# A change to a kernel

A Trainium2 kernel in raw Bass. Each change is traced through the code before it is run; then its result is given, and at the end why.

## The inputs

From the reference program:

~~~python
D_MODEL = 1024
BATCH = 1
SEQ = 256
DEPTH = 2
HEAD_DIM = 64
BLOCK = 128
LRU_WIDTH = D_MODEL // 2
LRU_BLOCKS = 8
LRU_BLOCK = LRU_WIDTH // LRU_BLOCKS
CONV_WIDTH = 4
LRU_C = 8.0
FOX_HEADS = (D_MODEL // 2) // HEAD_DIM
DIL_HEADS = (D_MODEL // 2) // HEAD_DIM
DIL_PATTERN = ((128, 1), (512, 4), (2048, 16))
SWA_Q_HEADS = (D_MODEL // 2) // HEAD_DIM
SWA_KV_HEADS = 2
SWA_WINDOW = 128
MEM_LEN = 256
XA_HEADS = 4
XA_HEAD_DIM = D_MODEL // XA_HEADS
D_FF = 4 * D_MODEL
ROPE_THETA = 10000.0
EPS = 1e-6
N_EVEN = (DEPTH + 1) // 2
N_ODD = DEPTH // 2
FOX_W = FOX_HEADS * HEAD_DIM
DIL_W = DIL_HEADS * HEAD_DIM
SWA_QW = SWA_Q_HEADS * HEAD_DIM
SWA_KW = SWA_KV_HEADS * HEAD_DIM
AB_IN = 2 * LRU_WIDTH + 3 * FOX_W + FOX_HEADS
AB_MIX = LRU_WIDTH + FOX_W
CD_IN = 3 * DIL_W + SWA_QW + 2 * SWA_KW
CD_MIX = DIL_W + SWA_QW
DEPTH_2 = 1
GRID_W = 64
N_Q_HEADS = 8
N_KV_HEADS = 2
ATTN_WIDTH = N_Q_HEADS * HEAD_DIM
KV_WIDTH = N_KV_HEADS * HEAD_DIM
Q_BLOCK = 128
DN_HEADS = 8
def setup_inputs(seed=0):
    out = dict(first_inputs(seed))
    for name, value in second_inputs(seed + 1).items():
        if name != "x":
            out[name + "_2"] = value
    return out
def setup_inputs(seed=0):
    import zlib
    import numpy as np
    out = dict(_drawn_inputs(seed))
    spreads = {}
    factors = {'lru_b_a': 8.0,
     'lru_b_i': 3.425,
     'cd_sink': 8.0,
     'xa_norm': 3.073,
     'b_ada_2': 5.005,
     'norm1_w_2': 3.358,
     'q_norm_w_2': 8.0,
     'k_norm_w_2': 8.0,
     'dn_norm_w_2': 7.719,
     'norm2_w_2': 3.332}
    for name, (base, spread) in spreads.items():
        noise = np.random.default_rng([zlib.crc32(name.encode()), seed]).standard_normal(out[name].shape)
        drawn = base * np.exp(spread * noise) if base else spread * noise
        out[name] = __import__('jax').numpy.asarray(drawn.astype(out[name].dtype))
    for name, factor in factors.items():
        out[name] = (out[name] * factor).astype(out[name].dtype)
    return out
~~~

## The kernel

This version passes the check below. Parts that the changes do not touch are left out, as marked.

~~~python
import math
from contextlib import ExitStack
import numpy as np
import concourse.bass as bass
from concourse import mybir
F32 = mybir.dt.float32
ALU = mybir.AluOpType
ACT = mybir.ActivationFunctionType
AX = mybir.AxisListType
P = 128
S = 256
D = 1024
DC = D // P
TT = S // P
# ... lines 15 to 23 left out
SLOTS = 6
# ... lines 25 to 103 left out
    for layer in range(2):
# ... lines 105 to 133 left out
def program(nc, a, out, plan):
    ctx = ExitStack()
    with ctx:
        def sb(name, n):
            return ctx.enter_context(nc.sbuf_tensor(name, [P, n], F32))
        def sem(name):
            return ctx.enter_context(nc.semaphore(name))
# ... lines 141 to 143 left out
        arena, lru_w_, rtp = sb("arena", 13104), sb("lru_w", 1024), sb("root_pairs", 1024)
        more, rt, rs, sml = sb("more", 1280), sb("root", S), sb("rstd", S), sb("sml", 760)
        pb = ctx.enter_context(nc.psum_tensor("pb", [P, 8, 512], F32))
        def view(t, at, *shape):
            v = t[:, at:at + math.prod(shape)]
            if len(shape) == 2:
                return v.rearrange("p (a b) -> p a b", a=shape[0])
            if len(shape) == 3:
                return v.rearrange("p (a b c) -> p a b c", a=shape[0], b=shape[1])
            return v
# ... lines 154 to 164 left out
        qT, kT, vt, yT = (view(arena, 2048 * i, *((2, 1024) if i == 2 else (DC, S))) for i in range(4))
        pr2, pr, pT = view(arena, 8192, 4, 2, S), view(arena, 9216, 2, 2, S), view(arena, 10240, 2, 512)
        sq, epsm = view(arena, 8192, DC, S), view(more, 1152, P)
        up, uc = view(side, 0, 4, 259), view(side, 1040, 4, S)
        gt = view(arena, 6144, 4, S)
        lru_w = view(lru_w_, 0, 8, P)
        l_r, l_i, l_a = view(side, 0, 4, S), view(arena, 8192, 4, S), view(arena, 9216, 4, S)
        l_g = view(lru_w_, 0, 4, S)
        fz = [arena[0:8, 1024 + S * i:1024 + S * (i + 1)] for i in range(4)]
        fy = [arena[0:8, 3072 + S * i:3072 + S * (i + 1)] for i in range(4)]
        cc = view(arena, 3072 + 3 * S, S)
        zr, ra, rb = view(arena, 6144, 14, S), view(arena, 9728, 2, S), view(arena, 10240, 2, S)
        hid, hrelu = view(arena, 0, FC, S), view(arena, 10240, 2, 512)
# ... lines 178 to 183 stand in the diff
        tA, tB = view(arena, 7168, 4, S), view(arena, 8192, 4, S)
        cth, dzt = view(arena, 5120, 4, S), view(more, 0, 4, S)
        gq, gk, gv = view(side, 0, 4, S), view(arena, 3072, 2, S), view(arena, 3584, 2, P)
        ra2, rb2 = view(arena, 4096, 2, S), view(arena, 4608, 2, S)
        gaT, d_o = view(side, 1024, 4, S), view(side, 0, 4, S)
        ktok, vtok = view(arena, 9216, 2, 512), view(arena, 10240, 2, 512)
        sqk, gsq, gksq = view(arena, 7168, DC, S), view(lru_w_, 0, 4, S), view(rtp, 0, 2, S)
        s_A, s_L, s_R, s_tmp = arena[:, 7168:8192], arena[:, 8192:9216], arena[:, 11312:12336], arena[:, 3840:4096]
        s_RT = s_A
        Tc, T64 = view(arena, 12336, 16, NB), view(arena, 5120, 16, 2 * NB)
        Xc, X6c = view(rtp, 0, 16, NB), view(lru_w_, 0, 16, 2 * NB)
        d_qg, d_kg = view(cons, LATE, 8, P), view(cons, LATE + 1024, 8, P)
        d_kd, d_S = view(arena, 4096, 2, 8, HD), view(arena, 11312, 2, 8, HD)
        d_vf, d_vs, d_v2 = view(more, 0, 2, 8, HD), view(arena, 7168, 2, 8, HD), view(arena, 8192, 2, 8, HD)
        osq = view(arena, 8192, 4, S)
        dnT = view(arena, 3072, 4, S)
        h2t, xe = (lru_w_, rtp), (view(hTt, 0, 4, 512), view(arena, 8192, 4, 512))
        rw = [more[0:NE, S * i:S * (i + 1)] for i in range(4)]
        Ph, Pq = view(arena, 10240, 2, 512), view(side, 1024, 2, 2 * P)
        tg, hg = view(side, 0, 2, S), view(side, 512, 2, S)
        hgT, yq, PGq = view(side, 1536, 2, 2, P), view(arena, 11264, 2, S), view(arena, 11776, 2, S)
# ... lines 205 to 218 left out
        top8, warm, eps2, gg, spare = small(8), small(1), small(1), small(8), small(4)
        units = [(a["w_dense"][u], *size) for u, size in enumerate(plan[0])]
        ada_units = plan[1]
        GATES_AT = plan[2]
# ... lines 223 to 225 left out
        slot_of = [u % SLOTS for u in range(GATES_AT)] + [R0, R1, R0, R1, R0, R1, LSLOT, R0]
        d_LT, d_AT, d_TT = (view(ring, i * UNIT, 2, 16, P) for i in (LSLOT, ASLOT, TSLOT))
        def last_in(slot, u):
            before = [v for v in range(u) if slot_of[v] == slot]
            return before[-1] if before else None
        def slot_at(i):
            return (ring, i * UNIT) if i < SLOTS else ((arena, 4096), (arena, 0))[i - SLOTS]
        def slot_ap(u):
            w, nr, ncol = units[u]
            t, at = slot_at(slot_of[u])
            if u >= NDENSE:
                return t[:, at:at + UNIT]
            return t[:, at:at + (nr // P) * ncol].rearrange("p (c n) -> p c n", n=ncol)
        ESLOT = [ASLOT, TSLOT, SLOTS, R1, SLOTS + 1, LSLOT, R0, GSLOT]
        for e in range(NE):
            for j in range(NU):
                units.append((a["w_experts"][NU * e + j], D, 512))
                slot_of.append(ESLOT[(NU * e + j) % len(ESLOT)])
        nth = [slot_of[:u + 1].count(slot_of[u]) for u in range(len(units))]
        sga, sgd = view(ring, GSLOT * UNIT, DC, S), view(ring, GSLOT * UNIT + DC * S, DC, S)
        loaded = [sem(f"slot_loaded{i}") for i in range(SLOTS + 2)]
        filled = [sem(f"bank_filled{i}") for i in range(8)]
        freed = [sem(f"bank_freed{i}") for i in range(8)]
# ... lines 249 to 254 stand in the diff
        mn_ready = sem("mem_normed")
        pads, uc_ready, gin_ready, gth_ready = sem("pads_zeroed"), sem("u_convolved"), sem("gelu_inner"), sem("gelu_tanh")
        hb_ready, ly_ready, la_ready = sem("half_biases"), sem("lru_exponent"), sem("lru_decay")
        lw_ready, lx_ready, lru_out = sem("lru_ratio"), sem("lru_root"), sem("lru_out")
        sp_abs, sp_exp, f_ready = sem("softplus_abs"), sem("softplus_exp"), sem("forget_cumulated")
        rot_ready = sem("rotated")
        mx_ready, p_ready, pn_ready, pt_ready = sem("row_max"), sem("probs_raw"), sem("probs_scaled"), sem("probs_turned")
        hid_ready = sem("mlp_squared")
        c_tanh, c_ready, ada_ready = sem("c_tanh"), sem("c_silu"), sem("modulation_rows_summed")
        cin_ready, cv_ready, cvt_ready, cvs_ready = sem("conv_in"), sem("convolved"), sem("conv_tanh"), sem("conv_silu")
        l2_sq, l2_ready = sem("head_squares"), sem("head_normed")
        ba_th, g_ready, gc_ready, gx_ready = sem("beta_tanh"), sem("log_decay"), sem("cumulated"), sem("decay_rate")
        dd_ready, dec_ready, er_ready = sem("decay_diff"), sem("decay_exp"), sem("decay_row_exp")
        kg_ready, kd_ready, ekd_ready, ekx_ready = sem("decayed_kq"), sem("decayed_k_rows"), sem("tile_decay"), sem("tile_exp")
        dn_ready, dzt_ready = sem("delta_gated"), sem("dz_tanh")
        mg_ready = sem("merged")
        rt_mx, rt_e, aff_ready = sem("router_max"), sem("router_exp"), sem("affinity")
        sel_ready, P_ready, PG_ready = sem("selection"), sem("one_hot"), sem("one_hot_gated")
        eth_ready, eg_ready, hg_ready = sem("expert_tanh"), sem("expert_gate"), sem("expert_hidden")
        fin_out = sem("result_chunks")
        dve_step, act_step = sem("dve_step"), sem("act_step")
        blocks_out, blocks_in, inv_out = sem("blocks_stored"), sem("blocks_loaded"), sem("inverses_stored")
        tc_in, tt_in, t64_in = sem("small_inverses_loaded"), sem("diagonals_loaded"), sem("wide_inverses_loaded")
        one_ready, tt_zero, t64_zero, solved = sem("identity"), sem("diagonals_zeroed"), sem("wide_zeroed"), sem("solved")
        inv_ready, s_zero = sem("head_roots_inverted"), sem("states_zeroed")
        blk_d, inv_d, invT_d = (nc.dram_tensor(name, (P, NB * NB), F32).ap() for name in ("blocks", "inverses", "inverses_turned"))
        block = ctx.enter_context(nc.Block())
        fillings = {}
        marks = [0] * 8
        taken = [0] * 8
        unit_read = {}
        STAGES = [("fox", 8), ("xa0", 4), ("dil", 8), ("swa", 8), ("xa1", 4), ("gqa", 8)]
        HEADS = dict(STAGES)
        FIRST_HEAD = {}
        for _s, _h in STAGES:
            FIRST_HEAD[_s] = sum(HEADS[s] for s in FIRST_HEAD)
        CAUSAL = {"fox": "m_fox", "dil": "m_dil", "swa": "m_swa"}
        FOX = [("fox", p) for p in range(4)]
        CD = [(stage, p) for stage in ("dil", "swa") for p in range(4)]
        WIDE = ("xa0", "xa1")
        FINISHED = (0, 1, 2, 3, 6, 7, 4, 5)
# ... lines 296 to 302 stand in the diff
        SUMMED = ("mem", "xa0", "mlp0", "cd", "xa1", "mlp1", "final")
        FOLDED = ("mlp0", "cd", "mlp1")
        def raw(k):
            return (lru_w_, rtp)[k // 4][:, S * (k % 4):S * (k % 4) + S]
        PAIRS = [gq[:, 0:2, :], gq[:, 2:4, :], gk]
        QROOT, QINV = rtp[0:16, 512:768], rtp[0:16, 768:1024]
        def at_n(h):
            return 8 * (h % 2) + 2 * (h // 2)
        def rows_of(g, n=NB):
            return slice(n * g, n * g + n)
        def copied(eng, *names):
            for name in names:
                b, _, use = fillings[name]
                eng.wait_ge(freed[b], use)
        def outs(stage):
            step = 1 if stage in WIDE else 2
            return [f"o{FIRST_HEAD[stage] + h}" for h in range(0, HEADS[stage], step)]
# ... lines 320 to 326 left out
        def _(pe):
            at, bank, hs = [0], [0], [0]
            def fill(name, b=None):
                if b is None:
                    b = bank[0]
                    bank[0] = (b + 1) % 4
                if taken[b]:
                    pe.wait_ge(freed[b], taken[b])
                taken[b] += 1
                fillings[name] = (b, None, taken[b])
                return pb[:, b, :]
            def mark(ins, name, complete=True, u=None):
                b, _, use = fillings[name]
                marks[b] += 1
                ins.then_inc(filled[b], 1)
                if complete:
                    fillings[name] = (b, marks[b], use)
                if u is not None:
                    unit_read[u] = (b, marks[b])
            def take():
# ... lines 347 to 350 left out
                pe.wait_ge(loaded[slot_of[u]], 16 * nth[u])
                return slot_ap(u), u
            def mm(o, l, r, st, sp):
                return nc.tensor.matmul(o, l, r, start=st, stop=sp)
            def chunk_wait(signal):
                base = hs[0]
                hs[0] += 8
                return lambda k: pe.wait_ge(signal, base + k + 1)
            def columns(tag, rhs, kc=DC, ready=None, middle=None, banks=(None, None), order=None):
                w, u = take()
                nt = w.shape[2] // P
                for b in range(0, nt, 2):
                    ps = fill(f"{tag}{b // 2}", banks[b // 2])
                    for j in range(2):
                        for i, k in enumerate(order or range(kc)):
# ... lines 366 to 372 left out
            def raw_columns(tag, norm_tag):
                base = 8 * FOLDED.index(norm_tag)
                columns(tag, raw, ready=lambda i: pe.wait_ge(raw_ready, base + i + 1), middle=norm_tag,
# ... lines 376 to 380 left out
            def rows(tag, lhs, w, u, c0, n):
                for t in range(TT):
                    ps = fill(f"{tag}{t}")
                    for k in range(DC):
                        last = mm(ps[:, 0:n], (lhs(k) if callable(lhs) else lhs[:, k, :])[:, t * P:(t + 1) * P], w[:, k, c0:c0 + n],
                                  k == 0, k == DC - 1)
                    mark(last, f"{tag}{t}", u=u if t == TT - 1 else None)
# ... lines 388 to 400 left out
            def gates(n, part, parts, b=None):
                if part == 0:
# ... lines 403 to 406 left out
                for m in range(2 * DC * part // parts, 2 * DC * (part + 1) // parts):
# ... lines 408 to 410 left out
                if part == parts - 1:
                    mark(last, f"sg{n // 2}_{n % 2}", u=u if n % 2 else None)
            proj = {}
            def open_projection(tag):
                proj["w"] = [take(), take()]
                proj["tag"] = tag
                proj["banks"] = [fill(f"{tag}{b // 2}_{b % 2}", b) for b in range(4)]
            def project(k, half_=None, first=False, final=False):
                for c in range(DC) if half_ is None else range(4 * half_, 4 * half_ + 4):
                    w, u = proj["w"][c // 4]
                    last = nc.tensor.matmul(proj["banks"][c // 2][:, (c % 2) * S:(c % 2 + 1) * S],
                                            w[:, k, (c % 4) * P:(c % 4 + 1) * P], yT[:, k, :],
                                            start=first and c % 2 == 0, stop=final, skip_group_check=True)
                    if final and c % 2:
                        mark(last, f"{proj['tag']}{c // 4}_{c % 4 // 2}", u=u if c % 4 == 3 else None)
            def between_fox(h, part):
                if h < 4:
                    if part == 0:
                        pe.wait_ge(lru_out, h + 1)
                    project(h, part, first=h == 0)
                elif h < 6:
                    copied(pe, f"o{2 * (h - 4)}")
                    project(h, part)
                elif h + part == 7:
                    copied(pe, "o4")
                    project(6, h - 6)
            def between_cd(g, part):
                if g >= 2 and (g + part) % 2 == 1:
                    c = (g - 2) // 2
                    copied(pe, f"o{FIRST_HEAD['dil'] + 2 * c}")
                    project(c, 1 - part, first=c == 0)
            def between_cross(stage, h, part):
                if h and (h > 1 or part):
                    k = 2 * (h - 1) - 1 + part
                    copied(pe, f"o{FIRST_HEAD[stage] + k // 2}")
                    project(k, first=k == 0)
            def paired(items, ready, between):
                def scores(item):
                    stage, p = item
                    if p == 0:
                        ready[stage]()
                    ps = [fill(f"s{first(item) + e}", 4 + e) for e in range(2)]
                    last = [None, None]
                    for qb in range(2):
                        nk = P if qb == 0 else S
                        for e in range(2):
                            q = qT[half(e), p if stage != "swa" else 4 + p, qb * P:(qb + 1) * P]
                            k = kT[half(e), p if stage != "swa" else 4 + p // 2, 0:nk]
                            last[e] = mm(ps[e][:, qb * S:qb * S + nk], q, k, True, stage != "fox")
                        if stage == "fox":
# ... lines 461 to 475 left out
                def weigh(item):
                    stage, p = item
                    n = first(item)
                    copied(pe, f"t{n}", f"t{n + 1}")
                    at_ = [512 + HD * (p // 2) if stage == "swa" else HD * (2 * p + e) for e in range(2)]
                    ps = fill(f"early{n}", 6)
                    for e in range(2):
                        last = mm(ps[half(e), 384:512], vt[:, 0, at_[e]:at_[e] + HD], pT[:, e, 0:P], True, True)
                    mark(last, f"early{n}")
                    ps = fill(f"o{n}", 7)
                    for kb in range(2):
                        for e in range(2):
                            last = mm(ps[half(e), 384:512], vt[:, kb, at_[e]:at_[e] + HD],
# ... lines 489 to 491 left out
                for i, item in enumerate(items):
# ... lines 493 to 500 left out
            def attention(stage, ready, between=None):
                h0, heads, wide = FIRST_HEAD[stage], HEADS[stage], stage in WIDE
# ... lines 503 to 507 left out
                def values(h, kb):
                    if wide:
                        return [vt[:, kb, 256 * h + P * j:256 * h + P * (j + 1)] for j in range(2)]
                    return [gv[:, kb, HD * (h // 4):HD * (h // 4) + HD]]
                def scores(h):
                    n = h0 + h
                    ps = fill(f"s{n}", 4 + n % 2)
                    for qb in range(2):
                        ops = operands(h)
                        for j, (q, k) in enumerate(ops):
# ... lines 518 to 529 left out
                def weigh(h):
# ... lines 531 to 535 left out
                    for j in range(2 if wide else 1):
                        o = ps[:, j * S:(j + 1) * S] if wide else ps[half(h), 0:S]
                        mm(o, values(h, 0)[j], pT[:, n % 2, 0:S], True, False)
                        last = mm(o, values(h, 1)[j], pT[:, n % 2, S:2 * S], False, True)
# ... lines 540 to 544 left out
                for h in range(heads):
                    if stage == "gqa" and h < 6:
# ... lines 547 to 552 left out
                    if stage == "gqa" and h < 6:
# ... lines 554 to 569 left out
            def turn_gates(e):
                pe.wait_ge(PG_ready, e + 1)
                ps = fill(f"pg{e}", 2)
                for t in range(TT):
# ... lines 574 to 593 left out
            def combine(e):
                copied(pe, f"dn{e}", f"pg{e}")
                for c in range(2):
                    for q in range(4):
                        last = nc.tensor.matmul(pb[:, 4 + q, c * S:(c + 1) * S], yq[quad(q), e % 2, c * P:(c + 1) * P],
                                                PGq[quad(q), e % 2, :], start=e == 0 and c == 0, stop=e == NE - 1,
                                                skip_group_check=True)
# ... lines 601 to 623 left out
            rows("ab_v", hT, w, u, 0, 512)
            def fox_ready():
                copied(pe, *(f"ab_{t}{i}" for t in "qkv" for i in range(2)))
                pe.wait_ge(f_ready, 1)
            open_projection("abo")
            paired(FOX, {"fox": fox_ready}, between_fox)
            norm_of_sum("mem", hT, 4)
            copied(pe, "o6")
            project(7, final=True)
            def cross(layer):
                columns(f"xk{layer}_0_", raw, ready=lambda k: pe.wait_ge(mn_ready, 9 * layer + k + 1), banks=(5, 6))
                norm_of_sum(f"xa{layer}")
# ... lines 636 to 650 stand in the diff
                project(7, final=True)
            def modulation(i):
                pe.wait_ge(ada_ready, i + 1)
                ps = fill(f"ada{i}", 4)
                for f in range(4):
                    last = mm(ps[:, f:f + 1], ada_acc[:, i % 4, f * P:(f + 1) * P], ones[:, 0:1], True, True)
                mark(last, f"ada{i}")
            def mlp(layer):
                raw_columns(f"up{layer}_0_", f"mlp{layer}")
                ready = chunk_wait(h_ready)
# ... lines 661 to 665 left out
                for i in range(8):
# ... lines 667 to 670 left out
                    down_unit[layer, i] = u
                    h = hid[:, 8 * g:8 * g + 8, :]
                    rows_ = {"11": lambda k: h[:, k, TOK[0]], "12": lambda k: h[:, 4 + k, TOK[0]], "22": lambda k: h[:, 4 + k, TOK[1]]}
                    rows_ |= {f"s{j + 1}": lambda k, j=j: hsum[j][:, k, :] for j in range(4)}
                    cols_ = {"11": lambda k: w[:, k, FEAT[0]], "21": lambda k: w[:, 4 + k, FEAT[0]], "22": lambda k: w[:, 4 + k, FEAT[1]],
                             "t1": lambda k: wsum[0][:, k, :], "t2": lambda k: wsum[1][:, k, :], "t3": lambda k: w[:, k, FEAT[1]],
                             "t4": wide_sum}
                    step = 8 * (8 * layer + i)
                    products = (((0, 0), "11", "11", 0), ((3, 1), "12", "21", 0), ((1, 1), "s1", "t1", 2),
                                ((2, 0), "s2", "t2", 4), ((1, 0), "22", "t4", 5), ((2, 1), "s3", "t3", 7), ((3, 0), "s4", "22", 8))
                    order = (0, 2, 3, 4, 5, 6, 1) if g == 3 else range(7)
                    for n in order:
# ... lines 683 to 685 left out
                        for k in range(4):
                            if side_ == 0 and n < 2 and k % 2 == 0:
                                pe.wait_ge(hid_ready, 16 * layer + 4 * g + 2 * n + k // 2 + 1)
                            last = nc.tensor.matmul(pq[j[0]][:, FEAT[j[1]]], rows_[l](k), cols_[r](k),
                                                    start=g == 0 and k == 0 and n < 4, stop=g == 3 and k == 3,
                                                    skip_group_check=True)
                        if n >= 2 or g == 3:
                            mark(last, f"pq{layer}_{side_}_{j[0]}", g == 3, u if n == order[-1] else None)
                            product_done[layer, i, n] = (pq_bank := fillings[f"pq{layer}_{side_}_{j[0]}"][0], marks[pq_bank])
                    if i == 0:
                        modulation(6 * layer + 5)
                    if i in (5, 7):
                        for f in (2, 3, 0, 1):
                            ps = fill(f"dn{layer}_{i // 4 - (i == 5)}_{f}", f)
                            for t in range(TT):
                                pe.wait_ge(q_ready, 8 * layer + 4 * (i == 7) + (4, 1, 3, 2)[2 * (f // 2) + t])
                                last = nc.tensor.transpose(ps[:, TOK[t]], quarters[2 * t + f // 2][:, (f % 2) * P:(f % 2 + 1) * P], ident)
# ... lines 703 to 716 left out
            rows("cd_vc", hT, w, u, 0, 512)
# ... lines 718 to 722 left out
            rows("cd_vd", hT, w, u, 2 * P, P)
# ... lines 724 to 736 left out
            sums = [fill("norm_final"), fill("norm_n1")]
            pe.wait_ge(sum_ready, SUMMED.index("final") + 1)
            mm(sums[0][:, 0:S], ones, sq[:, 0, :], True, False)
            mm(sums[1][:, 0:S], ones, raw(0), True, False)
            mm(sums[1][:, 0:S], epsm, sq[:, 0, :], False, False)
            pe.wait_ge(norm_sq, 8 * NORMS.index("final") + 16)
            mm(sums[1][:, 0:S], ones, raw(FINISHED[7]), False, False)
            mark(mm(sums[1][:, 0:S], epsm, sq[:, FINISHED[7], :], False, True), "norm_n1")
            mark(mm(sums[0][:, 0:S], ones, sq[:, FINISHED[7], :], False, True), "norm_final")
            ready = chunk_wait(h_ready)
            ps = fill("ba")
            for t in range(TT):
# ... lines 749 to 758 left out
            for t in range(TT):
# ... lines 760 to 763 left out
            def head_sums(tag, chunks, b=None):
                ps = fill(f"{tag}_sum", b)
                for i, (c, sq_, count) in enumerate(chunks):
# ... lines 767 to 784 left out
            rows("av", hT, w, u, 2 * P, P)
            def triangle(h):
                r, c = half(h), h // 2
                ps = fill(f"kk{h}", 4 + 2 * (h % 2))
                for t in range(TT):
# ... lines 790 to 794 left out
                for d in range(2):
                    for t in range(TT):
# ... lines 797 to 801 left out
            for i, tag in enumerate(("dv", "dz")):
# ... lines 803 to 824 left out
            attention("gqa", gqa_ready)
            pe.wait_ge(cvs_ready, 3)
            for i in range(2):
                for t in range(TT):
# ... lines 829 to 833 left out
            def one(b, rows_, at, n, l, r):
                return mm(pb[rows_, b, at:at + n], l, r, True, True)
# ... lines 836 to 890 left out
            copied(pe, *(f"tok{i}{t}" for i in range(2) for t in range(TT)))
# ... lines 892 to 919 left out
            for b in range(2):
                ps = [fill(f"do{e}{b}", (0, 6)[e] + b) for e in range(2)]
                for c in (2 * b, 2 * b + 1):
                    for t in range(TT):
# ... lines 924 to 958 left out
            for k in range(DC):
                ready(k)
                for t in range(TT):
                    last = nc.tensor.matmul(ps[:, 16 * t:16 * t + 16], hT[:, k, t * P:(t + 1) * P], w_rt[:, k, :],
                                            start=k == 0 and t == 0, stop=k == DC - 1, skip_group_check=True)
            mark(last, "router")
            for t in range(TT):
# ... lines 966 to 972 left out
            for t in range(TT):
# ... lines 974 to 977 left out
            for t in range(TT):
# ... lines 979 to 982 left out
            def gather(g, i, b=None):
                ps = fill(f"xe{g}{i}", b)
                for c in range(4):
                    for t in range(TT):
# ... lines 987 to 1003 left out
        def full(eng, name):
            b, m, _ = fillings[name]
            eng.wait_ge(filled[b], m)
            return pb[:, b, :], freed[b]
# ... lines 1008 to 1012 left out
        def _(sp):
# ... lines 1014 to 1038 left out
            for u in range(len(units)):
                w, nr, ncol = units[u]
                t, at = slot_at(slot_of[u])
                if u == 2:
                    sp.dma_start(lru_w_[:, :], a["lru_w"]).then_inc(lru_w_in, 16)
                    sp.dma_start(cons[:, EARLY:NCON], a["cons"][:, EARLY:NCON]).then_inc(late_in, 16)
                before = NDENSE - 1 if u == NDENSE + len(ESLOT) - 1 else last_in(slot_of[u], u)
# ... lines 1046 to 1055 left out
                elif before is not None:
                    b, m = unit_read[before]
                    sp.wait_ge(filled[b], m)
                n = nr // P * ncol
                sp.dma_start(t[:, at:at + n], w[:, 0:n]).then_inc(loaded[slot_of[u]], 16)
# ... lines 1061 to 1070 left out
        def _(pool):
# ... lines 1072 to 1074 left out
            pool.wait_ge(mn_ready, 9)
            for c in range(DC):
                nc.gpsimd.tensor_scalar(raw(c), memT[:, c, :], col("mem_norm1", c), None, ALU.mult).then_inc(mn_ready, 1)
# ... lines 1078 to 1082 left out
            pool.wait_ge(filled[b], m)
# ... lines 1084 to 1111 left out
        def _(act):
            def fn(o, i, f, **kw):
                return nc.scalar.activation(o, i, f, **kw)
            steps = [0]
            def link(ins):
                steps[0] += 1
                ins.then_inc(act_step, 1)
                act.wait_ge(act_step, steps[0])
            def copy(name, dst, src=lambda ps: ps, scale=1.0):
                ps, free = full(act, name)
                fn(dst, src(ps), ACT.Copy, scale=scale).then_inc(free, 1)
            def squares(src, names=None, signal=None, base=0, dst=sq):
                for c in range(DC):
                    if names is not None:
                        copied(act, names[c])
                    if signal is not None:
                        act.wait_ge(signal, base + c + 1)
# ... lines 1129 to 1151 left out
            def paired(items, out_of, more_=None):
                def exps(item):
                    stage, p = item
                    for e in range(2):
# ... lines 1156 to 1160 left out
                        if stage == "swa":
# ... lines 1162 to 1167 left out
                for i, item in enumerate(items):
# ... lines 1169 to 1175 left out
            def attention(stage, out_of):
                h0, heads, wide = FIRST_HEAD[stage], HEADS[stage], stage in WIDE
                def exps(h):
                    n = h0 + h
                    e = n % 2
                    act.wait_ge(mx_ready, n + 1)
                    ps, free = full(act, f"s{n}")
                    for qb in range(2):
                        ins = fn(pr[:, e, qb, :], pairs(ps)[:, qb, :], ACT.Exp, bias=nmx[:, e, qb:qb + 1],
                                 accum_out=den[:, e, qb:qb + 1])
                    ins.then_inc(free, 1)
                exps(0)
                for h in range(heads):
                    if h + 1 < heads:
                        exps(h + 1)
                    copy(f"t{h0 + h}", pT[:, (h0 + h) % 2, :])
                    if wide:
                        copy(f"o{h0 + h}", yT[:, 2 * h:2 * h + 2, :], pairs)
                    elif h % 2:
                        copy(f"o{h0 + h - 1}", out_of(h // 2), lambda ps: ps[:, 0:S])
                    if stage == "gqa" and h in (1, 3, 5):
                        gates(3 + h // 2)
# ... lines 1198 to 1231 left out
            for t in range(TT):
                copy(f"ab_v{t}", vt[:, t, 0:512])
# ... lines 1234 to 1237 left out
                    fn(hT[:, c:c + 4, :], memT[:, c:c + 4, :], ACT.Square).then_inc(norm_sq, 4)
            paired(FOX, lambda c: yT[:, 4 + c, :], mem_squares)
            def cross(layer, added):
                if layer == 0:
                    root("mem")
                pair_squares(added)
                for j in range(2):
                    copy(f"xk{layer}_0_{j}", kT[:, 2 * j:2 * j + 2, :], pairs)
                root(f"xa{layer}")
# ... lines 1247 to 1254 stand in the diff
            def mlp(layer):
                pair_squares(f"xo{layer}_")
                root(f"mlp{layer}")
                for n in range(16):
                    copied(act, f"up{layer}_{n // 2}_{n % 2}")
                    fn(hid[:, 2 * n:2 * n + 2, :], pairs(hrelu[:, n % 2, :]), ACT.Square).then_inc(hid_ready, 1)
                for i in range(2):
                    if i:
                        copied(act, *(f"dn{layer}_0_{f}" for f in range(4)))
                    b, m = product_done[layer, 4 * i + 3, 0]
                    act.wait_ge(filled[b], m)
                    ps = pb[:, b, :]
                    fn(quarters[0], ps[:, FEAT[0]], ACT.Copy).then_inc(q_copied, 1)
                    for c in FINISHED[4 * i:4 * i + 4]:
# ... lines 1269 to 1271 left out
                        else:
                            fn(sq[:, c, :], xT[:, c, :], ACT.Square)
                            fn(raw(c), xT[:, c, :], ACT.Square, scale=col("final_norm", c)).then_inc(norm_sq, 2)
# ... lines 1275 to 1279 left out
            for t in range(TT):
                copy(f"cd_vc{t}", vt[:, t, 0:512])
# ... lines 1282 to 1285 left out
            for t in range(TT):
                copy(f"cd_vd{t}", vt[:, t, 512:640], lambda ps: ps[:, 0:P])
# ... lines 1288 to 1293 left out
            fn(raw(1), ps[:, 0:S], ACT.Sqrt, scale=1.0 / D, bias=eps).then_inc(free, 1)
# ... lines 1295 to 1333 left out
            for t in range(TT):
# ... lines 1335 to 1355 left out
            attention("gqa", lambda c: gaT[:, c, :])
            for t in range(TT):
                copy(f"tok0{t}", ktok[:, t, :])
            for t in range(TT):
# ... lines 1360 to 1391 left out
            for t in range(TT):
# ... lines 1393 to 1395 left out
            for t in range(TT):
# ... lines 1397 to 1409 left out
        def _(dve):
            V = nc.vector
            steps = [0]
            def link(ins):
                steps[0] += 1
                ins.then_inc(dve_step, 1)
                dve.wait_ge(dve_step, steps[0])
# ... lines 1417 to 1431 left out
            def add(tag, gain=None):
                for i in range(4):
# ... lines 1434 to 1436 left out
                    if gain is not None:
                        copied(dve, name)
                        for c in (2 * i, 2 * i + 1):
                            V.tensor_scalar(raw(c), xT[:, c, :], gain(c), None, ALU.mult).then_inc(raw_ready, 1)
            def sum_pairs(tag):
                base = 8 * NORMS.index(tag)
                for i in range(1, 4):
                    dve.wait_ge(norm_sq, base + 2 * i + 2)
# ... lines 1445 to 1458 left out
            def paired(items, more_=None):
                for item in items:
                    stage, p = item
                    for e in range(2):
                        n = first(item) + e
                        ps, free = full(dve, f"s{n}")
                        for qb in range(2):
                            nk = P if qb == 0 else S
                            start = col("sink", 2 * p + e) if stage == "swa" else NEG
                            ins = V.tensor_tensor_reduce(
                                out=pr2[:, n % 4, qb, 0:nk], in0=ps[:, qb * S:qb * S + nk],
                                in1=con(CAUSAL[stage], 2, S)[:, qb, 0:nk],
# ... lines 1471 to 1474 left out
                    for e in range(2):
# ... lines 1476 to 1478 left out
                        if stage == "swa":
# ... lines 1480 to 1487 left out
            def attention(stage, between=None):
                h0, heads = FIRST_HEAD[stage], HEADS[stage]
                def row_max(h):
                    n = h0 + h
                    ps, free = full(dve, f"s{n}")
                    V.tensor_reduce(nmx[:, n % 2, :], pairs(ps), AX.X, ALU.max, negate=True).then_inc(mx_ready, 1)
                def scale(h):
                    n = h0 + h
                    e = n % 2
                    copied(dve, f"s{n}")
                    link(V.reciprocal(den[:, e, :], den[:, e, :]))
                    for qb in range(2):
                        ins = V.tensor_scalar(pr[:, e, qb, :], pr[:, e, qb, :], den[:, e, qb:qb + 1], None, ALU.mult)
                    ins.then_inc(pn_ready, 1)
                row_max(0)
                for h in range(heads):
                    if h + 1 < heads:
                        row_max(h + 1)
                    scale(h)
                    if between is not None:
                        between(h)
# ... lines 1509 to 1566 left out
                link(V.tensor_tensor(hT[:, 0:4, :], hT[:, 0:4, :], hT[:, 4:8, :], ALU.add))
                link(V.tensor_tensor(hT[:, 0:2, :], hT[:, 0:2, :], hT[:, 2:4, :], ALU.add))
                V.tensor_tensor(hT[:, 0, :], hT[:, 0, :], hT[:, 1, :], ALU.add).then_inc(sum_ready, 1)
            paired(FOX, sum_memory)
            invert("mem")
            for c in range(DC):
                V.scalar_tensor_tensor(raw(c), memT[:, c, :], col("mem_norm0", c), rs[:, :], ALU.mult, ALU.mult).then_inc(mn_ready, 1)
            add("abo")
            dve.wait_ge(mn_ready, 8)
            V.tensor_tensor(memT, memT, by_rstd(DC), ALU.mult).then_inc(mn_ready, 1)
# ... lines 1577 to 1583 stand in the diff
                w, acc = slot_ap(u)[:, k, :], ada_acc[:, i % 4, :]
                if k == 0:
                    if i == 0:
                        dve.wait_ge(c_ready, 1)
                    dve.wait_ge(loaded[slot_of[u]], 16 * nth[u])
                    link(V.tensor_scalar(acc, w, csil[:, 0:1], None, ALU.mult))
                    return
                ins = V.scalar_tensor_tensor(acc, w, csil[:, k:k + 1], acc, ALU.mult, ALU.add)
                if k < DC - 1:
                    link(ins)
# ... lines 1594 to 1598 left out
            def mlp(layer, gain=None):
# ... lines 1600 to 1629 left out
                for at, c in enumerate(FINISHED):
# ... lines 1631 to 1636 left out
                    if gain is not None:
                        copied(dve, name)
                        V.tensor_scalar(raw(c), xT[:, c, :], gain(c), None, ALU.mult).then_inc(raw_ready, 1)
# ... lines 1640 to 1643 left out
            def prepare(layer, i):
                u, g = down_unit[layer, i], i % 4
                w, h = slot_ap(u), hid[:, 8 * g:8 * g + 8, :]
                step = 8 * (8 * layer + i)
                def used(n):
                    if i:
                        b, m = product_done[layer, i - 1, n]
                        dve.wait_ge(filled[b], m)
# ... lines 1652 to 1657 left out
                dve.wait_ge(loaded[slot_of[u]], 16 * nth[u])
                w11, w12, w21, w22 = (w[:, HALF[a_], FEAT[b_]] for a_ in range(2) for b_ in range(2))
                h11, h12, h21, h22 = (h[:, HALF[b_], TOK[a_]] for a_ in range(2) for b_ in range(2))
                used(2)
                combine(wsum[0], w12, w11, ALU.subtract)
                combine(hsum[0], h21, h22, ALU.add)
                used(3)
                dve.wait_ge(ws_ready, step + 2)
                combine(wsum[1], w22, wsum[0], ALU.subtract)
                combine(hsum[1], hsum[0], h11, ALU.subtract)
                used(4)
                dve.wait_ge(ws_ready, step + 4)
                combine(wsum[2], wsum[1][:, 0:3, :], w21[:, 0:3, :], ALU.subtract, False)
                combine(wide_sum(3), wsum[1][:, 3, :], w21[:, 3, :], ALU.subtract)
                used(5)
                combine(hsum[2], h11, h21, ALU.subtract)
                combine(w12, w22, w12, ALU.subtract)
                used(6)
                combine(hsum[3], h12, hsum[1], ALU.subtract)
            def collect(layer, i):
                banks = [fillings[f"pq{layer}_{i}_{j}"][0] for j in range(4)]
                ps = [pb[:, b, :] for b in banks]
                def product(n):
                    b, m = product_done[layer, 4 * i + 3, n]
                    dve.wait_ge(filled[b], m)
                c11, c12, c21, c22 = quarters
                dve.wait_ge(q_copied, 2 * layer + i + 1)
                product(5)
                link(V.tensor_tensor(c12, c11, ps[2][:, FEAT[0]], ALU.add))
                link(V.tensor_tensor(c22, c12, ps[2][:, FEAT[1]], ALU.add))
                link(V.tensor_tensor(c12, c12, ps[1][:, FEAT[1]], ALU.add))
                V.tensor_tensor(c21, c22, ps[1][:, FEAT[0]], ALU.subtract).then_inc(q_ready, 1)
                V.tensor_tensor(c22, c22, ps[1][:, FEAT[1]], ALU.add).then_inc(q_ready, 1)
                product(1)
                V.tensor_tensor(c12, c12, ps[3][:, FEAT[0]], ALU.add).then_inc(q_ready, 1)
                V.tensor_tensor(c11, c11, ps[3][:, FEAT[1]], ALU.add).then_inc(q_ready, 1)
                for j, b in enumerate(banks):
                    V.memset(spare[:, j:j + 1], 0.0).then_inc(freed[b], 1)
            def add_both(at):
                c = FINISHED[at]
                dve.wait_ge(norm_sq, 8 * NORMS.index("final") + 2 * at + 2)
                for first_, other in ((sq[:, 0, :], sq[:, c, :]), (raw(0), raw(c))):
# ... lines 1700 to 1744 left out
            link(V.reciprocal(rs[:, :], raw(1)))
# ... lines 1746 to 1765 left out
            for t in range(TT):
# ... lines 1767 to 1778 left out
            for t in range(TT):
# ... lines 1780 to 1789 left out
            V.tensor_tensor(ekd, sp_a[0], gct, ALU.subtract).then_inc(ekd_ready, 1)
# ... lines 1791 to 1795 left out
            def differences(h):
                ps, _ = full(dve, f"gr{h}")
                for j in range(4):
                    d, t = j // 2, j % 2
                    ins = V.scalar_tensor_tensor(d_LT[:, d, at_n(h) + t, :], ps[:, j * P:(j + 1) * P],
                                                 gct[:, t, 8 * d + h:8 * d + h + 1], neg[:, d, :], ALU.subtract, ALU.add)
# ... lines 1802 to 1838 left out
            def substitute(j):
# ... lines 1840 to 1843 left out
                link(V.tensor_tensor(result[:, j + 1:NB, 0:w], result[:, j + 1:NB, 0:w], tmp, ALU.subtract))
# ... lines 1845 to 1854 left out
            attention("gqa", solve)
# ... lines 1856 to 1948 left out
            def gated(e):
                V.tensor_tensor(Pq[:, e % 2, :].rearrange("p (t q r) -> p t q r", t=TT, q=4),
                                Ph[:, :, e * CAP:(e + 1) * CAP].unsqueeze(2).broadcast_to([P, TT, 4, CAP]),
                                aff[:, :, e:e + 1].unsqueeze(3).broadcast_to([P, TT, 4, CAP]), ALU.mult).then_inc(PG_ready, 1)
# ... lines 1953 to 1974 left out
def kernel(**inputs):
# ... lines 1976 to 2019 left out
    weights = {name: a[name][0] for name in ("ab_w_in", "ab_w_out", "cd_w_in", "cd_w_out", "w_ada_2", "w_in_2",
# ... lines 2021 to 2026 left out
    for u, (w, r0, nr, c0, ncol) in enumerate(units):
        part = w[r0:r0 + nr, c0:c0 + ncol].reshape(nr // P, P, ncol).transpose(1, 0, 2)
# ... lines 2029 to 2037 left out
~~~

## The check

Each version is built for the chip and then run in the instruction-level simulator with its race detector on. The run must end, and the outputs must be finite and agree with the reference within bounds. A version can fail by a data race, a semaphore race, a deadlock, NaN or inf, wrong values, a read of memory that it has not written, or a refusal by the build. The simulator fills memory that was never written with NaN and refuses most reads of bytes that still belong to an earlier tile.

## Change 1, to the kernel above

~~~diff
--- before.py
+++ after.py
@@ -178,6 +178,8 @@
         ada_acc = view(arena, 8192, 4, 512)
         wsum = [view(arena, 10240, 4, S), view(arena, 11264, 4, S), view(arena, 12288, 3, S)]
         hsum = [view(hTt, 512 * i, 4, P) for i in range(4)]
+        vw = [view(arena, 6144, 4, S), view(arena, 7168, 4, S), view(arena, 10240, 4, S)]
+        vh = [view(arena, 11264 + 512 * i, 4, P) for i in range(3)] + [view(more, 0, 4, P)]
         quarters = [more[:, S * i:S * (i + 1)] for i in range(4)]
         cv, cp = view(arena, 0, 12, S), view(arena, 8192, 12, 260)
         dz = view(arena, 6144, 4, S)
@@ -249,6 +251,7 @@
         small_in, late_in, lru_w_in = sem("small_loaded"), sem("constants_loaded"), sem("lru_w_loaded")
         x_in, mem_in, out_sent = sem("x_loaded"), sem("mem_loaded"), sem("out_sent")
         hs_ready = sem("h_scaled")
+        vw_ready, vh_ready, vp_ready, v_ready = sem("value_weights_summed"), sem("memory_summed"), sem("value_copied"), sem("values")
         ws_ready, q_copied, q_ready = sem("weights_and_rows_summed"), sem("first_product_copied"), sem("quarters")
         norm_sq, h_ready = sem("norm_squares"), sem("h_ready")
         sum_ready, raw_ready = sem("squares_summed"), sem("raw_rows")
@@ -296,7 +299,7 @@
         HALF = (slice(0, 4), slice(4, 8))
         TOK = (slice(0, P), slice(P, S))
         FEAT = (slice(0, S), slice(S, 2 * S))
-        product_done, down_unit = {}, {}
+        product_done, down_unit, value_unit = {}, {}, {}
         def wide_sum(k):
             return wsum[2][:, k, :] if k < 3 else rs[:, :]
         NORMS = ("ab", "mem", "xa0", "mlp0", "cd", "xa1", "mlp1", "final", "n1", "n2")
@@ -636,15 +639,37 @@
                 columns(f"xk{layer}_1_", raw)
                 for i in range(2):
                     w, u = take()
-                    rows(f"xv{layer}_{i}_", raw, w, u, 0, 512)
+                    value_unit[layer, i] = u
+                    n_ = 2 * layer + i
+                    pv = [fill(f"pv{layer}_{i}_{j}", j if i else 4 + j) for j in range(4)]
+                    m = [view(t, 0, 4, S) for t in (lru_w_, rtp)]
+                    rows_ = {"11": lambda k: m[0][:, k, TOK[0]], "12": lambda k: m[1][:, k, TOK[0]], "22": lambda k: m[1][:, k, TOK[1]]}
+                    rows_ |= {f"s{j + 1}": lambda k, j=j: vh[j][:, k, :] for j in range(4)}
+                    cols_ = {"11": lambda k: w[:, k, FEAT[0]], "21": lambda k: w[:, 4 + k, FEAT[0]], "22": lambda k: w[:, 4 + k, FEAT[1]],
+                             "t3": lambda k: w[:, k, FEAT[1]]}
+                    cols_ |= {t: lambda k, j=j: vw[j][:, k, :] for j, t in enumerate(("t1", "t2", "t4"))}
+                    for n, (j, l, r, sums, weights) in enumerate((((0, 0), "11", "11", 0, 0), ((3, 1), "12", "21", 0, 0),
+                                                                  ((1, 1), "s1", "t1", 1, 1), ((2, 0), "s2", "t2", 2, 2),
+                                                                  ((1, 0), "22", "t4", 0, 3), ((2, 1), "s3", "t3", 3, 4),
+                                                                  ((3, 0), "s4", "22", 4, 0))):
+                        if sums:
+                            pe.wait_ge(vh_ready, 4 * layer + sums)
+                        if weights:
+                            pe.wait_ge(vw_ready, 4 * n_ + weights)
+                        for k in range(4):
+                            last = nc.tensor.matmul(pv[j[0]][:, FEAT[j[1]]], rows_[l](k), cols_[r](k),
+                                                    start=k == 0 and n < 4, stop=k == 3, skip_group_check=True)
+                        mark(last, f"pv{layer}_{i}_{j[0]}", True, u if n == 6 else None)
+                        product_done["value", layer, i, n] = (pv_bank := fillings[f"pv{layer}_{i}_{j[0]}"][0], marks[pv_bank])
                 ready = chunk_wait(h_ready)
                 columns(f"xq{layer}_0_", hT, ready=ready)
                 columns(f"xq{layer}_1_", hT)
                 open_projection(f"xo{layer}_")
                 stage = f"xa{layer}"
-                attention(stage, lambda: copied(
-                    pe, *(f"x{t}{layer}_{i}_{j}" for t in "qkv" for i in range(2) for j in range(2))),
-                    lambda h, part: between_cross(stage, h, part))
+                def all_copied():
+                    pe.wait_ge(v_ready, 8 * (layer + 1))
+                    copied(pe, *(f"x{t}{layer}_{i}_{j}" for t in "qk" for i in range(2) for j in range(2)))
+                attention(stage, all_copied, lambda h, part: between_cross(stage, h, part))
                 project(5)
                 copied(pe, *outs(stage))
                 project(6)
@@ -1247,8 +1272,9 @@
                 for j in range(2):
                     copy(f"xk{layer}_1_{j}", kT[:, 4 + 2 * j:6 + 2 * j, :], pairs)
                 for i in range(2):
-                    for t in range(TT):
-                        copy(f"xv{layer}_{i}_{t}", vt[:, t, 512 * i:512 * (i + 1)])
+                    b, m = product_done["value", layer, i, 0]
+                    act.wait_ge(filled[b], m)
+                    fn(vt[:, 0, 512 * i:512 * i + S], pb[:, b, 0:S], ACT.Copy).then_inc(vp_ready, 1)
                 for i in range(4):
                     copy(f"xq{layer}_{i // 2}_{i % 2}", qT[:, 2 * i:2 * i + 2, :], pairs, 1.0 / 16)
                 attention(f"xa{layer}", None)
@@ -1577,7 +1603,63 @@
             def cross(layer):
                 sum_pairs(f"xa{layer}")
                 norm(f"xa{layer}", lambda c: col(f"xa_norm{layer}", c))
+                prepare_values(layer, 0)
+                prepare_values(layer, 1)
+                collect_values(layer, 0)
+                collect_values(layer, 1)
                 attention(f"xa{layer}")
+            def prepare_values(layer, i):
+                u, base = value_unit[layer, i], 4 * (2 * layer + i)
+                w = slot_ap(u)
+                w11, w12, w21, w22 = (w[:, HALF[a_], FEAT[b_]] for a_ in range(2) for b_ in range(2))
+                m = [view(t, 0, 4, S) for t in (lru_w_, rtp)]
+                h11, h12, h21, h22 = (m[b_][:, :, TOK[a_]] for a_ in range(2) for b_ in range(2))
+                def used(n):
+                    if i:
+                        b, done = product_done["value", layer, 0, n]
+                        dve.wait_ge(filled[b], done)
+                def summed(j):
+                    dve.wait_ge(vw_ready, base + j)
+                dve.wait_ge(loaded[slot_of[u]], 16 * nth[u])
+                if i == 0:
+                    dve.wait_ge(mn_ready, 9 * layer + 8)
+                used(2)
+                V.tensor_tensor(vw[0], w12, w11, ALU.subtract).then_inc(vw_ready, 1)
+                if i == 0:
+                    V.tensor_tensor(vh[0], h21, h22, ALU.add).then_inc(vh_ready, 1)
+                summed(1)
+                used(3)
+                V.tensor_tensor(vw[1], w22, vw[0], ALU.subtract).then_inc(vw_ready, 1)
+                if i == 0:
+                    dve.wait_ge(vh_ready, 4 * layer + 1)
+                    V.tensor_tensor(vh[1], vh[0], h11, ALU.subtract).then_inc(vh_ready, 1)
+                summed(2)
+                used(4)
+                V.tensor_tensor(vw[2], vw[1], w21, ALU.subtract).then_inc(vw_ready, 1)
+                if i == 0:
+                    V.tensor_tensor(vh[2], h11, h21, ALU.subtract).then_inc(vh_ready, 1)
+                V.tensor_tensor(w12, w22, w12, ALU.subtract).then_inc(vw_ready, 1)
+                if i == 0:
+                    dve.wait_ge(vh_ready, 4 * layer + 2)
+                    V.tensor_tensor(vh[3], h12, vh[1], ALU.subtract).then_inc(vh_ready, 1)
+            def collect_values(layer, i):
+                banks = [fillings[f"pv{layer}_{i}_{j}"][0] for j in range(4)]
+                p = [pb[:, b, :] for b in banks]
+                c11, c12, c21, c22 = (vt[:, t, 512 * i + S * f:512 * i + S * (f + 1)] for t in range(TT) for f in range(2))
+                dve.wait_ge(vp_ready, 2 * layer + i + 1)
+                for n in (4, 5, 6):
+                    b, done = product_done["value", layer, i, n]
+                    dve.wait_ge(filled[b], done)
+                link(V.tensor_tensor(c12, c11, p[2][:, FEAT[0]], ALU.add))
+                V.tensor_tensor(c11, c11, p[3][:, FEAT[1]], ALU.add).then_inc(v_ready, 1)
+                link(V.tensor_tensor(c22, c12, p[2][:, FEAT[1]], ALU.add))
+                link(V.tensor_tensor(c12, c12, p[1][:, FEAT[1]], ALU.add))
+                V.tensor_tensor(c21, c22, p[1][:, FEAT[0]], ALU.subtract).then_inc(v_ready, 1)
+                V.tensor_tensor(c12, c12, p[3][:, FEAT[0]], ALU.add).then_inc(v_ready, 1)
+                dve.wait_ge(v_ready, 4 * (2 * layer + i) + 3)
+                V.tensor_tensor(c22, c22, p[1][:, FEAT[1]], ALU.add).then_inc(v_ready, 1)
+                for j, b in enumerate(banks):
+                    V.memset(spare[:, j:j + 1], 0.0).then_inc(freed[b], 1)
                 add(f"xo{layer}_", lambda c: col(f"mlp_norm{layer}", c))
             def weigh_modulation(i, k):
                 u = [v for v in ada_units if ada_units[v] == i][0]
~~~

### Trace

1. The hunks in order.
 - Views: `vw` = arena 6144, 7168 and 10240, 1024 columns each. `vh` = arena 11264, 11776 and 12288, 512 columns each, plus `more` 0..511.
 - Semaphores: `vw_ready, vh_ready, vp_ready, v_ready`.
 - Dictionary `value_unit`.
 - PE: `rows(f"xv...")` becomes seven products per value unit into four banks, 4..7 for i=0 and 0..3 for i=1. The wait before attention becomes `v_ready` >= 8(layer+1) plus the q and k copies.
 - ACT: the `xv` copies become one copy of the first product, which increments `vp_ready`.
 - DVE: `cross` calls `prepare_values` twice, `collect_values` twice, then `attention`. The two new functions are placed between `attention(...)` and the old context line `add(f"xo{layer}_", ...)`.

2. Do the new views fit, and who held those bytes? The last `vh` arena column is 12288+511 = 12799, and `arena` has 13104. No tensor grows. `yT` covers 6144..8191 and `pT` covers 10240..11263. In layer 0, DVE reaches `prepare_values` after `add("abo")`, which needs the final projection, the last reader of that `yT` and itself behind `copied(pe, "o6")`. `sq` ends at 10239 and touches none of them. Where `memT` lies is in left-out lines, so no claim is made about it.

3. Are the sums written before PE reads them? With n_=0, product 2 waits `vh_ready` 1 and `vw_ready` 1. Product 3 waits 2 and 2, product 4 waits `vw_ready` 3, product 5 waits 3 and 4, and product 6 waits `vh_ready` 4. DVE emits vw[0], vh[0], vw[1], vh[1], vw[2], vh[2], the in-place `w12`, then vh[3]. Every count matches its operand: `t3` reads `w[:, k, FEAT[1]]` for k 0..3 only after the fourth increment. No product reads the original w12. For i=1 the base is 4, and `used(2)`, `used(3)`, `used(4)` hold each rewrite of vw until the i=0 product that read it is done. In-place w12 belongs to another unit. On DVE itself, `summed(1)`, `summed(2)` and the `vh_ready` waits supply the semaphore that the Trainium skill's VectorE page asks for in a same-engine read after write. This part closes.

4. Is the memory operand complete? `dve.wait_ge(mn_ready, 9 * layer + 8)` gives 8 for layer 0, DVE's eight raw chunks. For layer 1 it gives 17: nine from DVE plus eight from the Pool loop `for c in range(DC)`. PE's own `xk` columns wait for the same counts through 9*layer+k+1. Closed.

5. PSUM flags: `start=k == 0 and n < 4`. Products 0, 1, 2, 3 start in relative banks 0, 3, 1, 2. Products 4, 5, 6 write the other half of banks 1, 2, 3 without start. The Trainium skill's PSUM page says a start clears the whole bank's bits, so the first write of the other half overwrites and later k add. The start comes earlier in PE order, so the sums stand. Bank 0 gets no write after product 0, and ACT waits for that mark before its copy, so there is no collision there.

6. The collection for i=0, up to its memsets. `vp_ready` >= 1 covers c11. The waits on products 4, 5, 6 cover banks 1..3, since PE completes matmuls in order. c12 is linked before c22 reads it, c22 is linked before c21, and `v_ready` >= 3 precedes the last c22 update. That update makes `v_ready` 4. Four memsets then raise `freed[4]` to `freed[7]`. Each instruction takes one PSUM input. Sound so far.

7. What follows the memsets? The diff shows
 `V.memset(spare[:, j:j + 1], 0.0).then_inc(freed[b], 1)`
 and then, as context with the indent of a function body,
 `add(f"xo{layer}_", lambda c: col(f"mlp_norm{layer}", c))`.
 The innermost function open at that point is `collect_values`. `cross` ended at `attention(f"xa{layer}")`, because `def prepare_values` follows it directly. Could the `for` own the line? No, its body is one level deeper. So `add` is now the tail of `collect_values`: it runs inside `collect_values(0, 0)`, again in `collect_values(0, 1)`, and no longer after attention.

8. Does that `add` block DVE? Lines 1434 to 1436 are left out, but the printed part, reached because a gain is passed, is `copied(dve, name)`, which waits for `freed[b]` to reach the use number of the `xo0_` filling. `open_projection` places that filling in banks 0..3 through `fill(..., b)`. PE is traced before DVE, so the name exists at build time and the use number is the late one.

9. Can `freed[0..3]` reach that number? The i=1 value products fill the same banks: `fill(f"pv0_1_{j}", j)`. Their use is released only by the memsets of `collect_values(0, 1)`, which DVE issues after the blocked `add`. PE goes on to `columns("xq0_0_", hT, ...)`. Its banks rotate through 0..3, and `fill` does `pe.wait_ge(freed[b], taken[b])`, which now includes the pv0_1 use. That release has not happened, so PE stops at the first xq fill. The xq and xo fillings of these banks both come later in PE order, so their releases are also missing.

10. Could PE pass some other way? Further on, `all_copied` wants `v_ready` >= 8. `collect_values(0, 0)` has given 4, and the other 4 are in `collect_values(0, 1)`. The xo marks come from `project(7, final=True)`, after attention. So the projection depends on attention, attention on the second collection, and the second collection on an `add` that needs the projection. DVE's queue is in order, so nothing in it can overtake. ACT also waits for xq and attention scores from PE and supplies none of the missing releases.

11. Remaining place: `attention("xa0")` on DVE is never reached, so `mx_ready` for xa0 stays short and ACT's `exps` stays behind too. A doubled residual add would be the next defect, but it needs the first `add` to finish.

12. Weighing. The product schedule, views and flags show no fault in the printed lines. The displaced `add` closes a cycle between DVE and PE in layer 0 on every schedule, before any output is stored. The forecast is that the run does not end.

Verdict before the run: it deadlocks (chance of passing: 3 in 100).

### Result

The version deadlocked.

~~~text
DeadlockException: Deadlock detected!
simulate(): machine quiescent with 21 timeline(s) still parked — deadlock:
  core 0 I-6013: parked on SemWait { wait: SyncWait { sync_type: semaphore, id: 108, ant_name: Some("bank_filled0"), wait_mode: sem_ge_imm, wait_value: Some(8), wait_reg: None }, receive_overhead_ns: 0 }
  core 0 I-632: parked on SemWait { wait: SyncWait { sync_type: semaphore, id: 119, ant_name: Some("bank_freed3"), wait_mode: sem_ge_imm, wait_value: Some(6), wait_reg: None }, receive_overhead_ns: 12 }
  core 0 I-6401: parked on SemWait { wait: SyncWait { sync_type: semaphore, id: 116, ant_name: Some("bank_freed0"), wait_mode: sem_ge_imm, wait_value: Some(17), wait_reg: None }, receive_overhead_ns: 8 }
  core 0 I-6632: parked on SemWait { wait: SyncWait { sync_type: semaphore, id: 111, ant_name: Some("bank_filled3"), wait_mode: sem_ge_imm, wait_value: Some(8), wait_reg: None }, receive_overhead_ns: 8 }
  core 0 I-7795: parked on SemWait { wait: SyncWait { sync_type: semaphore, id: 108, ant_name: Some("bank_filled0"), wait_mode: sem_ge_imm, wait_value: Some(9), wait_reg: None }, receive_overhead_ns: 7 }
[cut]
~~~

## Trying a fix

Steps 7 to 10 found this fault. The cut message names no engines; `bank_filled0` at 9 is likely the `xo0_` product that the displaced `add` needs, and `bank_freed3` at 6 PE's first `xq0` bank. The repair must run `add` once per `cross`, after `attention`.

~~~diff
--- before.py
+++ after.py
@@ -1609,4 +1609,5 @@
                 collect_values(layer, 1)
                 attention(f"xa{layer}")
+                add(f"xo{layer}_", lambda c: col(f"mlp_norm{layer}", c))
             def prepare_values(layer, i):
                 u, base = value_unit[layer, i], 4 * (2 * layer + i)
@@ -1661,5 +1662,4 @@
                 for j, b in enumerate(banks):
                     V.memset(spare[:, j:j + 1], 0.0).then_inc(freed[b], 1)
-                add(f"xo{layer}_", lambda c: col(f"mlp_norm{layer}", c))
             def weigh_modulation(i, k):
                 u = [v for v in ada_units if ada_units[v] == i][0]
~~~

Both collections now finish before any wait on `xo`: they release banks 0 to 7 and bring `v_ready` to 8 per layer, so PE can pass the `xq` fills and attention. The residual is added once and `raw_ready` keeps its old count. The seven products and their signs recombine correctly. What remains is who holds `more` 0..511 and arena 11264..12799 in the left-out lines, a modest risk. Chance of passing: 82 in 100.

The patched version passed the check.

The pass confirms that `add` belonged in `cross` after `attention`, and the patched version was not run on a chip. The patch cures the fault: it moves one line, adds no wait, and gives up nothing of the seven products or their collection. Reading `bank_filled0` and `bank_freed3` as particular waits stays likely, since the head of `add` and the first `xq0` bank lie in left-out lines. No run tested the other hunks one by one.

## Why change 1 failed

The rule comes from the code: a wait is fatal if every path to its increments leads back through the wait itself, because nothing behind it in an in-order queue can overtake. Before the change, `add` was the last line of `cross`, behind `attention`, which feeds the projection. A chip would be harmed too: the Trainium skill's page on debugging hangs lists unsatisfiable semaphore waits as a cause of hangs (not run).

The trace in hindsight. The forecast was right. Step 7 decided it by giving the context line to its new owner, and steps 8 to 10 closed the cycle. Step 8 leans on left-out lines at the head of `add`: which wait there parks DVE first, a filled or a freed one, is not printed, but both belong to the late xo0_ filling. The second fault named in step 11, the doubled residual add, is gone in the patched version, where `add` runs once per layer after attention. The pass also supports steps 3 to 6 in the simulator.

To carry over. When new nested functions are inserted inside an existing function's body, check which function owns the unchanged lines after them, and whether any wait in those lines now stands before the increments it depends on.
